# A change to a kernel

A Trainium2 kernel in raw Bass for eight cores. Each change is traced through the code before it is run; then its result is given, and at the end why.

## The inputs

From the reference program:

~~~python
D_MODEL = 1024
BATCH = 16
SEQ = 256
DEPTH = 2
DEC_BATCH = 4
DEC_SEQ = 2048
GRID_W = 64
N_DIR = 2
S5_WIDTH = D_MODEL // 2
S5_GROUP_CH = 16
S5_GROUPS = S5_WIDTH // S5_GROUP_CH
S5_STATE = 64
GLA_WIDTH = D_MODEL // 2
GLA_HEADS = 4
GLA_DV = GLA_WIDTH // GLA_HEADS
GLA_DK = GLA_DV // 2
GLA_KEY_WIDTH = GLA_HEADS * GLA_DK
GLA_GATE_RANK = 16
GLA_GATE_NORM = 16.0
GLA_CHUNK = 32
EPS = 1e-6
IN_WIDTHS = (S5_WIDTH, S5_WIDTH, GLA_KEY_WIDTH, GLA_KEY_WIDTH, GLA_WIDTH, GLA_WIDTH, GLA_GATE_RANK, D_MODEL, D_MODEL)
D_IN = sum(IN_WIDTHS)
def setup_inputs(seed: int = 0) -> dict:
    key = jax.random.key(seed)
    ks = jax.random.split(key, 32)
    nrm = lambda i, shape, s=1.0: s * jax.random.normal(ks[i], shape, jnp.float32)
    d = D_MODEL
    lam_im_base = math.pi * jnp.arange(S5_STATE, dtype=jnp.float32)
    return {
        'x_prompt': nrm(0, (BATCH, SEQ, d)),
        'x_sample': nrm(1, (DEC_BATCH, DEC_SEQ, d)),
        'c': nrm(2, (DEC_BATCH, d)),
        'state_s5_re': nrm(3, (DEC_BATCH, DEPTH, N_DIR, S5_GROUPS, S5_STATE), 0.3),
        'state_s5_im': nrm(4, (DEC_BATCH, DEPTH, N_DIR, S5_GROUPS, S5_STATE), 0.3),
        'state_gla': nrm(5, (DEC_BATCH, DEPTH, N_DIR, GLA_HEADS, GLA_DK, GLA_DV), 0.3),
        'c_ctx': nrm(6, (d,)),
        'norm_g': 1.0 + nrm(7, (DEPTH, d), 0.02),
        'w_mod': nrm(8, (DEPTH, d, 3 * d), d ** -0.5),
        'b_mod': nrm(9, (DEPTH, 3 * d), 0.02),
        'w_in': nrm(10, (DEPTH, d, D_IN), d ** -0.5),
        'gla_wg_up': nrm(11, (DEPTH, N_DIR, GLA_GATE_RANK, GLA_KEY_WIDTH), GLA_GATE_RANK ** -0.5),
        'gla_bg': nrm(12, (DEPTH, N_DIR, GLA_KEY_WIDTH), 0.1),
        'gla_norm_g': 1.0 + nrm(13, (DEPTH, GLA_WIDTH), 0.02),
        's5_lam_re': -0.5 + nrm(14, (DEPTH, N_DIR, S5_GROUPS, S5_STATE), 0.01),
        's5_lam_im': lam_im_base + nrm(15, (DEPTH, N_DIR, S5_GROUPS, S5_STATE), 0.01),
        's5_log_dt': jax.random.uniform(ks[16], (DEPTH, N_DIR, S5_GROUPS), jnp.float32,
                                        math.log(1e-3), math.log(1e-1)),
        's5_b_re': nrm(17, (DEPTH, S5_GROUPS, S5_STATE, S5_GROUP_CH), (2 * S5_GROUP_CH) ** -0.5),
        's5_b_im': nrm(18, (DEPTH, S5_GROUPS, S5_STATE, S5_GROUP_CH), (2 * S5_GROUP_CH) ** -0.5),
        's5_c_re': nrm(19, (DEPTH, S5_GROUPS, S5_GROUP_CH, S5_STATE), S5_STATE ** -0.5),
        's5_c_im': nrm(20, (DEPTH, S5_GROUPS, S5_GROUP_CH, S5_STATE), S5_STATE ** -0.5),
        's5_d': nrm(21, (DEPTH, S5_WIDTH)),
        'w_glu': nrm(22, (DEPTH, S5_WIDTH, S5_WIDTH), S5_WIDTH ** -0.5),
        'b_glu': nrm(23, (DEPTH, S5_WIDTH), 0.02),
        'w_pa': nrm(24, (DEPTH, S5_WIDTH, d), S5_WIDTH ** -0.5),
        'w_pb': nrm(25, (DEPTH, GLA_WIDTH, d), GLA_WIDTH ** -0.5),
        'w_o': nrm(26, (DEPTH, d, d), d ** -0.5),
        'final_norm_g': 1.0 + nrm(27, (d,), 0.02),
    }
~~~

## The kernel

This version passes the check below. Parts that the changes do not touch are left out, as marked.

~~~python
import math
import numpy as np
from contextlib import ExitStack
import concourse.bass as bass
import concourse.mybir as mybir
from concourse.bass_utils import run_bass_kernel_spmd
F32 = mybir.dt.float32
BF16 = mybir.dt.bfloat16
I32 = mybir.dt.int32
AF = mybir.ActivationFunctionType
ALU = mybir.AluOpType
AP = bass.AP
D = 1024
DIN = 4624
DEPTH = 2
NSEG = 8
T = NSEG * 256
NT = T // 128
# ... lines 19 to 24 stand in the diff
TWO_PI = 2.0 * math.pi
class Stream:
    def __init__(self, sem, name, step, known):
        self.sem, self.name, self.step, self.n = sem, name, step, 0
        self.known = known
        self.at = {}
    def inc(self, ins, *key):
        self.n += self.step
        self.at[key] = self.n
        ins.then_inc(self.sem, self.step)
        return ins
    def value(self, key):
        if key in self.at:
            return self.at[key]
        return self.known[self.name][key] if self.known is not None else 1
class Eng:
# ... lines 41 to 43 left out
    def wait_ge(self, st, *key):
        v = st.value(key)
        if self.seen.get(st.name, 0) < v:
            self.i.wait_ge(st.sem, v)
            self.seen[st.name] = v
    def on(self, ins, st, *key):
        v = st.value(key)
        if self.seen.get(st.name, 0) < v:
            ins._wait_ge(st.sem, v)
            self.seen[st.name] = v
        return ins
def build(known=None):
# ... lines 56 to 58 left out
    def stream(name, step=1):
        streams[name] = Stream(es.enter_context(nc.semaphore(name)), name, step, known)
        return streams[name]
    pe, act, dve, pool, sp = Eng(nc.tensor), Eng(nc.scalar), Eng(nc.vector), Eng(nc.gpsimd), Eng(nc.sync)
# ... lines 63 to 75 left out
    wgu_d = din("gla_wg_up", [DEPTH, 2, 16, 256])
# ... lines 77 to 88 left out
    xs_d = nc.dram_tensor("xs_scr", [128, 8 * T], F32, kind="Internal")
    TB_Bt = [nc.dram_tensor("tb_bt%d" % l, [128, 16384], BF16, kind="Internal") for l in range(DEPTH)]
# ... lines 91 to 94 left out
    class Region:
        def __init__(self, start):
            self.top = start
        def __call__(self, name, cols, dt, parts=128):
            off = self.top
            self.top = off + (cols * size[dt] + 31) // 32 * 32
            return nc.alloc_sbuf_tensor_at(name, [parts, cols], dt, offset=off)
    def V(t, rowlen, off, dims, p0=0, np_=128):
        return AP(t, p0 * rowlen + off, [[rowlen, np_]] + [list(d) for d in dims])
# ... lines 104 to 111 stand in the diff
    onesD = keep("onesD", 128, BF16)
    onesH = keep("onesH", 128, BF16)
    maskTz = keep("maskTz", 256, F32)
    mask4 = keep("mask4", 512, F32)
    maskc = keep("maskc", T, BF16)
    flags = keep("flags_sb", 2, F32)
    condT = keep("condT", 8, F32)
    scond = keep("scond", 8, BF16)
    modv = keep("modv", 24, F32)
    gs = keep("gs", 8, F32)
    gate_l = keep("gate_l", 8, F32)
    fng = keep("fng", 8, F32)
    eps_t = keep("eps_t", 1, F32)
    kk = keep("kk", NK, F32)
    kki = keep("kki", NK, I32)
    vecs = [keep("vecs%d" % l, 44, F32) for l in range(DEPTH)]
    PH = keep.top
# ... lines 129 to 149 left out
    wo = r("wo", 8192, BF16)
# ... lines 151 to 201 left out
    CR = r("CR", 512, F32)
# ... lines 203 to 207 left out
    Eb = r("Eb", 8192, BF16)
    U8 = Xb = bufB
    yT = Ut
# ... lines 211 to 217 stand in the diff
    VT = r("VT", NT * 256, BF16)
    LSP = [r("LSP%d" % d, T, F32) for d in range(2)]
    CS = [r("CS%d" % d, T, F32) for d in range(2)]
    TOT = [r("TOT%d" % d, NT, F32) for d in range(2)]
    EBL = [r("EBL%d" % d, NT, F32) for d in range(2)]
    EBF = [r("EBF%d" % d, NT, F32) for d in range(2)]
    QE = [r("QE%d" % d, T, BF16) for d in range(2)]
    KE = [r("KE%d" % d, T, BF16) for d in range(2)]
    KET = [r("KET%d" % d, NT * 128, BF16) for d in range(2)]
    SH = [r("SH%d" % d, NT * 128, BF16) for d in range(2)]
    PM = [r("Pm%d" % i, 512, BF16) for i in range(4)]
    TS = [r("Tst%d" % i, 128, F32) for i in range(4)]
    SX = [r("Sx%d" % i, 128, F32) for i in range(4)]
    GEXT = [r("gext%d" % d, 128, F32) for d in range(2)]
    OSQ = [r("osq%d" % i, 512, BF16) for i in range(2)]
    ors = r("ors", 512, F32)
    ORL = r("orl", 512, F32)
    ORS = [r("ors%d" % i, 512, F32) for i in range(2)]
    PS = [es.enter_context(nc.psum_tensor("ps%d" % i, [128, 512], F32)) for i in range(8)]
    PSB = [p.bitcast(BF16) for p in PS]
    def hTs(kt, t0, n):
        return hT[:, kt * T + t0: kt * T + t0 + n]
# ... lines 240 to 247 stand in the diff
    s_pos = stream("pos")
    s_posa = stream("posa")
    s_xin = [stream("xin_%d" % i, 16) for i in range(2)]
# ... lines 251 to 281 left out
    s_so = stream("s5_out", 16)
# ... lines 283 to 290 left out
    s_lv = stream("glu_v")
    s_wgu = stream("wgu_in", 16)
    s_gp = stream("gla_p")
# ... lines 294 to 298 left out
    s_lgm = stream("lg_mm")
# ... lines 300 to 303 left out
    s_gx = [stream("gext_%d" % d, 16) for d in range(2)]
    s_sm = stream("st_mm")
    s_sv = stream("st_v")
    s_sa = stream("st_a")
    s_so2 = [stream("gla_out%d" % i, 16) for i in range(4)]
# ... lines 309 to 313 left out
    s_ov = stream("o_v")
# ... lines 315 to 317 left out
    s_mm = stream("mg_mm")
# ... lines 319 to 325 left out
    blocks = []
# ... lines 327 to 330 left out
    for l in range(DEPTH):
# ... lines 332 to 343 left out
        for part, (wp, mcol) in enumerate(((w_pa_d, 2576), (w_pb_d, 3600))):
            for b in range(4):
                wblk("p%d" % part, l, b, wp, 4, b * 256, 256)
                wblk("m%d" % part, l, b, w_in_d, 8, mcol + b * 256, 256)
                if l + 1 < DEPTH:
                    k = part * 4 + b
                    for i in range(k * 12 // 8, (k + 1) * 12 // 8):
                        wblk("mod", l + 1, i, w_mod_d, 8, i * 256, 256)
        for b in range(4):
            wblk("wo", l, b, w_o_d, 8, b * 256, 256)
    order = {(n, l, i): wi for wi, (n, l, i, *_) in enumerate(blocks)}
    ring = {}
    for key in order:
        if key[0] != "wo":
            ring[key] = len(ring)
    ring_key = {v: k for k, v in ring.items()}
    def w_shape(name, l, i):
        _, _, _, w, kt, c0, n = blocks[order[(name, l, i)]]
# ... lines 362 to 368 stand in the diff
        if name == "u":
            return s_um, (l, 15)
        if name == "ga":
            return s_gam, (l, i * 2 + 1, NTT - 1)
        if name == "glu":
            return s_lm, (l, 3, NTT - 1)
        if name == "gl":
            return s_glm, (l, NTT - 1)
        if name in ("q", "k"):
            return s_qm, (l, i, name, NTT - 1)
        if name == "v":
            return s_qm, (l, i, "v", NT - 1)
# ... lines 381 to 417 stand in the diff
        s_const.inc(g.memset(ones_f[:], 1.0), "ones")
        g.memset(onesD[:], 1.0 / 1024.0)
        g.memset(onesH[:], 1.0 / 128.0)
# ... lines 421 to 438 left out
    def pool_tables(l):
# ... lines 440 to 461 left out
            re, im = r2, i2
        pool.wait_ge(s_par, "all")
        for comp in range(2):
# ... lines 465 to 481 stand in the diff
        s_par.inc(s.dma_start(out=condT[:], in_=cond_d.ap()), "cond")
        s_par.inc(s.dma_start(out=fng[:], in_=fng_d.ap()), "fng")
        for l in range(DEPTH):
            s_par.inc(s.dma_start(out=vecs[l][:], in_=vec_d.ap()[l]), "all" if l == 1 else "v0")
        sp_tab_params(0)
    def sp_tab_params(l):
        t, s = TAB[l], sp.i
        if l == 1:
            sp.wait_ge(s_ov, 0, 1, 1, NTT - 1)
# ... lines 491 to 496 left out
    def sp_tab_in_store(l, b, i):
        jq, d, n = b // 2, b % 2, b * 2 + i
        sp.wait_ge(s_ta, l, "stg", b, i)
        dst = AP(TB_Bt[l], (jq * 4 + i * 2) * 1024 + d * 128, [[16384, 128], [256, 8], [1, 128]])
# ... lines 501 to 509 left out
    def tables_end(eng, l):
        for d in range(2):
            eng.wait_ge(s_tst[d], l, 7, d)
            eng.wait_ge(s_tgo[d], l, 6 + d)
            eng.wait_ge(s_tzo[d], l, 2 + d)
        eng.wait_ge(s_tao, l)
        eng.wait_ge(s_tp, l, "AA")
        eng.wait_ge(s_tm, l, "Z", 7, 1)
    def sp_x(tt):
# ... lines 519 to 521 left out
        src = V(x_d, 8 * T, tt * 512, [[T, 8], [1, 512]])
        s_xin[tt % 2].inc(sp.i.dma_start(out=V(XT[tt % 2], 4096, 0, [[512, 8], [1, 512]]), in_=src), tt)
    def sp_xs(tt):
        sp.wait_ge(s_xadd, tt)
        dst = V(xs_d, 8 * T, tt * 512, [[T, 8], [1, 512]])
        s_xst[tt % 2].inc(sp.i.dma_start(out=dst, in_=V(XT[tt % 2], 4096, 0, [[512, 8], [1, 512]])), tt)
    def sp_tables_in(l):
        s = sp.i
        tables_end(sp, l)
# ... lines 531 to 539 left out
        s_tin.inc(s.dma_start(out=Bt[:], in_=TB_Bt[l].ap()), l)
        s_tin2.inc(s.dma_start(out=AAs[:], in_=TB_A[l].ap()), l, 0)
        s_tin2.inc(s.dma_start(out=EX[:], in_=s5ext_d.ap()[l]), l)
        s_tin3.inc(s.dma_start(out=Tz[:], in_=TB_Tz[l].ap()), l, 0)
    def sp_tables_in2(l):
        sp.wait_ge(s_xm, l, 15)
        for d in range(2):
            s_tin3.inc(sp.i.dma_start(out=GT[d][:], in_=TB_GT[l][d].ap()), l, 1 + d)
# ... lines 548 to 558 stand in the diff
                sp.wait_ge(s_lv, l, 3, NTT - 1)
            else:
                sp.wait_ge(s_sv, l, c - 1, "T", 0, d)
                sp.wait_ge(s_sa, l, c - 1, 0, d)
            s_gx[d].inc(sp.i.dma_start(out=GEXT[d][:], in_=glaext_d.ap()[l, d, c]), l, c)
    def sp_gla_out(l, c, k, d):
        si = 2 * d + (k // 2) % 2
        sp.wait_ge(s_gp, l, c, k, d)
        s_so2[si].inc(sp.i.dma_start(out=glao_d.ap()[l, k // 2, d, c], in_=SX[si][:]), l, c, k, d)
    def sp_xo(l, tt):
# ... lines 569 to 572 left out
        elif l == 0:
            sp.wait_ge(s_xst[tt], NTT - 2 + tt)
            tables_end(sp, 1)
        else:
            sp.wait_ge(s_mm, l, 1, 0, 0, 0)
        src = V(xs_d, 8 * T, tt * 512, [[T, 8], [1, 512]])
        s_xo[tt % 2].inc(sp.i.dma_start(out=V(XO[tt % 2], 4096, 0, [[512, 8], [1, 512]]), in_=src), l, tt)
    def sp_xos(l, tt):
# ... lines 581 to 585 left out
        dst = V(y_d if last else xs_d, 8 * T, tt * 512, [[T, 8], [1, 512]])
        s_xos[tt % 2].inc(sp.i.dma_start(out=dst, in_=V(XO[tt % 2], 4096, 0, [[512, 8], [1, 512]])), l, tt)
    def pe_mod(l, b):
        wv = pe_w("mod", l, b)
        pe.wait_ge(s_scond)
        if b == 0 and l == 1:
            pe.wait_ge(s_lgv, 0, 1, 1, "KE")
            pe.wait_ge(s_ov, 0, 1, 1, NTT - 1)
        for oc in range(2):
# ... lines 595 to 603 left out
        s_mod.inc(dve.i.tensor_tensor(modv[:], PS[7][:, 0:24], vecs[l][:, 0:24], ALU.add), l, "mod")
        s_mod.inc(dve.on(dve.i.scalar_tensor_tensor(gs[:], modv[:, 8:16], 1.0, vecs[l][:, 24:32], ALU.add, ALU.mult), s_mod, l, "mod"), l, "gs")
# ... lines 606 to 621 left out
    def act_norm_out(l, tt, xt):
        act.wait_ge(s_nx, l, tt)
        act.wait_ge(s_mod, l, "gs")
        for c in range(8):
            ins = act.i.activation(hTs(c, tt * 512, 512), xt[:, c * 512:(c + 1) * 512], AF.Identity, bias=modv[:, c:c + 1], scale=gs[:, c:c + 1])
# ... lines 627 to 630 left out
    def dve_pos():
        dve.wait_ge(s_posa, "freq")
        for c in range(4):
            ins = dve.i.tensor_scalar(pang[:, c * NP:(c + 1) * NP], pidx[:, 2:2 + NP], freq[:, (c % 2):(c % 2) + 1],
# ... lines 635 to 640 left out
    def dve_range(st, key, t1, t2, ang):
        st.inc(dve.i.tensor_scalar(t1, ang, 1.0 / TWO_PI, MAGIC, ALU.mult, ALU.add), *key, 1)
        dve.wait_ge(st, *key, 1)
        st.inc(dve.i.tensor_scalar(t1, t1, -MAGIC, None, ALU.add), *key, 2)
        dve.wait_ge(st, *key, 2)
        st.inc(dve.i.scalar_tensor_tensor(t2, t1, -TWO_PI, ang, ALU.mult, ALU.add), *key, 3)
        dve.wait_ge(st, *key, 3)
        st.inc(dve.i.tensor_scalar(t2, t2, -math.pi, math.pi, ALU.max, ALU.min), *key)
    def dve_x(tt):
# ... lines 650 to 652 left out
        for h in range(2):
            xv = V(xt, 4096, h * 2048, [[512, 4], [64, 8], [1, 64]])
            if h == 0:
                pv = V(pet, 4 * NP, tt * 8, [[NP, 4], [1, 8], [0, 64]])
            else:
                pv = V(pet, 4 * NP, NROW, [[NP, 4], [0, 8], [1, 64]])
            ins = dve.i.tensor_tensor(xv, xv, pv, ALU.add)
        s_xadd.inc(ins, tt)
    def dve_tables(l):
# ... lines 662 to 665 left out
        if l == 1:
            dve.wait_ge(s_ov, 0, 1, 1, NTT - 1)
# ... lines 668 to 670 left out
        for comp, dst in ((0, t.lrd), (1, t.th)):
# ... lines 672 to 709 left out
        def cmul(key, o_re, o_im, a_re, a_im, b_re, b_im, q1, q2, neg):
# ... lines 711 to 719 left out
            dve.wait_ge(s_tv, l, *key)
# ... lines 721 to 768 left out
    def act_tables(l):
        t = TAB[l]
        if l == 1:
            act.wait_ge(s_ov, 0, 1, 1, NTT - 1)
# ... lines 773 to 780 left out
        for b in range(-1, 8):
            for i in range(2):
                if b >= 0:
# ... lines 784 to 787 left out
                    for comp in range(2):
                        ins = act.i.copy(V(t.stg[n % 2], 1024, comp * 64, [[256, 4], [128, 2], [1, 64]]), V(PSB[6], 1024, comp * 128, [[256, 4], [64, 2], [1, 64]]))
# ... lines 790 to 794 left out
    def pe_tables(l):
        t = TAB[l]
        for _ in range(3):
            yield
        for b in range(-1, 8):
            for i in range(2):
                if b >= 0:
# ... lines 802 to 817 left out
                    p0, hin = i * 64, 1 - d
# ... lines 819 to 828 left out
        for _ in range(3):
# ... lines 830 to 841 left out
        s_tao.inc(sp.i.dma_start(out=TB_A[l].ap(), in_=TAB[l].AA[:]), l)
    def step(gen, n=1):
        for _ in range(n):
            next(gen, None)
    def drain(gen):
        for _ in gen:
            pass
    def pe_u(l):
# ... lines 850 to 866 left out
        for gb in range(8):
            pe.wait_ge(s_uea, l, 14)
            pe.wait_ge(s_uev, l, 15)
            for gi in range(8):
                mm = pe.i.transpose(PSB[gb][:, gi * 128:(gi + 1) * 128], U8[:, (gb * 8 + gi) * 128:(gb * 8 + gi + 1) * 128], ident_b[:])
            s_utm.inc(mm, l, gb)
    def u8_out(s):
        return V(U8, RL, s * 16, [[256, 32], [1, 16]])
    def s5_space(eng, l):
# ... lines 876 to 881 left out
        else:
            tables_end(eng, 0)
            eng.wait_ge(s_tv, 0, "tz", 7, 1)
            eng.wait_ge(s_nx, 0, NTT - 1)
            for tt in range(NTT):
                eng.wait_ge(s_xst[tt % 2], tt)
# ... lines 888 to 895 stand in the diff
            s_utea.inc(act.on(act.i.copy(Ut[:, gb * 1024:(gb + 1) * 1024], PSB[gb][:, 0:1024]), s_utm, l, gb), l, gb)
    def dve_u(l):
# ... lines 898 to 900 left out
        for gb in range(1, 8, 2):
            s_utev.inc(dve.on(dve.i.tensor_copy(Ut[:, gb * 1024:(gb + 1) * 1024], PSB[gb][:, 0:1024]), s_utm, l, gb), l, gb)
# ... lines 903 to 933 left out
    def dve_chain(l):
# ... lines 935 to 941 left out
        if l == 1:
            dve.wait_ge(s_so, 0)
# ... lines 944 to 960 left out
        for k in range(7):
            here = both(CR, 512, k, 263 - 2 * k, [[128, 2], [8, 16]])
            swap = both(CR, 512, k + 128, 263 - 2 * k, [[-128, 2], [8, 16]])
            nxt = both(CR, 512, k + 1, 261 - 2 * k, [[128, 2], [8, 16]])
# ... lines 965 to 976 left out
    def act_chain(l):
        for q in range(16):
            act_ga(l, q)
        for i in range(16):
            cur = CR if i == 0 else E[(i - 1) % 2]
            w = ("cr", 7) if i == 0 else ("two", i - 1)
            s_cc.inc(act.on(act.i.copy(V(Eb, RL, i * 64, [[1024, 8], [32 + (15 - 2 * i) * 64, 2], [1, 32]]), V(cur, 512, 0, [[1, 8], [256, 2], [8, 32]])), s_cv, l, "t2x", w, i), l, i)
    def pe_ga(l):
        for q in range(16):
            oc, tt = q // 4, q % 4
            wv = pe_w("ga", l, oc // 2)
# ... lines 988 to 991 left out
            for kt in range(8):
                mm = pe.i.matmul(PS[q % 8][:], wv[:, kt, (oc % 2) * 128:(oc % 2 + 1) * 128], hTs(kt, tt * 512, 512), start=(kt == 0), stop=(kt == 7))
# ... lines 994 to 1003 stand in the diff
    def pe_y(l):
        pe.wait_ge(s_tin3, l, 2)
# ... lines 1006 to 1054 left out
    def pe_glu(l):
        wv = pe_w("glu", l, 0)
        pe.wait_ge(s_yte, l, 3, 1)
        for q in range(16):
            oc, tt = q // 4, q % 4
# ... lines 1060 to 1064 left out
    def act_glu(l):
        for q in range(16):
            oc, tt = q // 4, q % 4
            act.wait_ge(s_lm, l, oc, tt)
            if q >= 2:
                act.wait_ge(s_lv, l, (q - 2) // 4, (q - 2) % 4)
            s_la.inc(act.i.activation(sgtA[q % 2][:], PS[q % 8][:], AF.Sigmoid, bias=vecs[l][:, 32 + oc:33 + oc], scale=1.0), l, oc, tt)
    def dve_glu(l):
        for q in range(16):
            oc, tt = q // 4, q % 4
            o = oc * T + tt * 512
            sg_ = sgtA[q % 2]
            s_lv.inc(dve.on(dve.i.tensor_tensor(sg_[:], yT[:, o:o + 512], sg_[:], ALU.mult), s_la, l, oc, tt), l, "t", q)
            s_lv.inc(dve.on(dve.i.tensor_tensor(ya[:, o:o + 512], ya[:, o:o + 512], sg_[:], ALU.mult), s_lv, l, "t", q), l, oc, tt)
    def pe_gla_in(l):
        wv = pe_w("gl", l, 0)
        for tt in range(NTT):
            pe.wait_ge(s_la, l, 2 + tt // 4, tt % 4)
            for kt in range(8):
                mm = pe.i.matmul(PS[tt][0:16, :], wv[:, kt, :], hTs(kt, tt * 512, 512), start=(kt == 0), stop=(kt == 7))
# ... lines 1085 to 1094 stand in the diff
        if c == 1:
            pe.wait_ge(s_oa, l, 0, 1, NTT - 1, "rt")
            pe.wait_ge(s_ov, l, 0, 1, NTT - 1)
        for which in ("q", "k"):
            wv = pe_w(which, l, c)
            for tt in range(NTT):
# ... lines 1101 to 1105 left out
                for kt in range(8):
                    mm = pe.i.matmul(PS[g][:], wv[:, kt, :], hTs(kt, tt * 512, 512), start=(kt == 0), stop=(kt == 7))
# ... lines 1108 to 1110 left out
        for n in range(NT):
# ... lines 1112 to 1117 left out
            for kt in range(8):
                mm = pe.i.matmul(PS[n % 8][:, 0:256], hTs(kt, n * 128, 128), wv[:, kt, :], start=(kt == 0), stop=(kt == 7))
            s_qm.inc(mm, l, c, "v", n)
    def act_qkv(l, c):
        if c == 1:
# ... lines 1123 to 1142 stand in the diff
                b = tt * 2 + d
                pe.wait_ge(s_qe, l, c, "v", 8 + b)
                o = d * 256 + c * 128
                mm = pe.i.matmul(PS[b][:], wgu[0:16, o:o + 128], GL[0:16, tt * 512:(tt + 1) * 512], start=True, stop=True)
                s_lgm.inc(mm, l, c, d, tt)
# ... lines 1148 to 1156 left out
    def act_prep(l, c):
# ... lines 1158 to 1160 left out
        if c == 0:
            act.wait_ge(s_lv, l, 3, NTT - 1)
        else:
            for d in range(2):
                act.wait_ge(s_lgv, l, 0, d, "KE")
                act.wait_ge(s_sv, l, 0, "T", NT - 1, d)
                act.wait_ge(s_gp, l, 0, NT - 1, d)
            act.wait_ge(s_om, l, 0, 1, NTT - 1)
        for tt in range(NTT):
# ... lines 1170 to 1178 left out
    def dve_prep(l, c):
# ... lines 1180 to 1185 left out
        else:
            dve.wait_ge(s_lv, l, 3, NTT - 1)
# ... lines 1188 to 1204 left out
    def pe_state(l, c):
        pe.wait_ge(s_qe, l, c, "v", NT - 1)
        for k in range(NT):
            for d in range(2):
# ... lines 1209 to 1211 left out
                if k >= 2:
                    pe.wait_ge(s_sv, l, c, "T", k - 2, d)
# ... lines 1214 to 1219 left out
    def dve_state(l, c):
        v = dve.i
        for d in range(2):
            if c == 1:
                dve.wait_ge(s_sa, l, 0, NT - 1, d)
            s_sv.inc(dve.on(v.tensor_scalar(EBF[d][:], EBL[d][:], flags[:, 1:2], None, ALU.mult), s_lga, l, c, d, "ebl"), l, c, "EBF", d)
            dve.wait_ge(s_sv, l, c, "EBF", d)
        for k in range(NT):
            for d in range(2):
                n = k if d == 0 else NT - 1 - k
                b = 4 + (2 * k + d) % 4
                Tc, Tn = TS[d * 2 + k % 2], TS[d * 2 + (k + 1) % 2]
                pv = n - 1 if d == 0 else n + 1
                dve.wait_ge(s_sm, l, c, k, d)
                if k >= 2:
                    dve.wait_ge(s_sa, l, c, k - 1, d)
                    if k % 2 == 0:
                        dve.wait_ge(s_gp, l, c, k - 1, d)
                elif c == 1:
                    dve.wait_ge(s_gp, l, 0, NT - 1, d)
                if k == 0:
                    s_sv.inc(dve.on(v.tensor_tensor(Tn[:], PS[b][:, 0:128], GEXT[d][:], ALU.add), s_gx[d], l, c), l, c, "T", k, d)
                else:
# ... lines 1243 to 1262 stand in the diff
            h2, tt = items[i]
            for half in range(2):
                b = (i * 2 + half) % 4
# ... lines 1266 to 1277 left out
        pe.wait_ge(s_sa, l, c, NT - 1, 0)
        pe.wait_ge(s_sa, l, c, NT - 1, 1)
        for d in range(2):
            pe.wait_ge(s_sv, l, c, "T", NT - 1, d)
        scores(0)
        for i, (h2, tt) in enumerate(items):
# ... lines 1284 to 1286 left out
            if i >= 2:
                pe.wait_ge(s_ov, l, c, items[i - 2][0], items[i - 2][1])
# ... lines 1289 to 1301 left out
    def act_out(l, c):
        items = [(h2, tt) for h2 in range(2) for tt in range(NTT)]
        for i, (h2, tt) in enumerate(items):
# ... lines 1305 to 1313 left out
            if i >= 2:
                act.wait_ge(s_ov, l, c, *items[i - 2])
            s_oa.inc(act.i.activation(ORS[i % 2][:], ORL[:], AF.Exp, scale=-0.5), l, c, h2, tt, "rt")
    def dve_out(l, c):
# ... lines 1318 to 1326 left out
        for i, (h2, tt) in enumerate(items):
# ... lines 1328 to 1332 left out
            s_ov.inc(v.scalar_tensor_tensor(yb[:, o:o + 512], PS[4 + i % 2][:], vecs[l][:, 40 + h:41 + h], ORS[i % 2][:], ALU.mult, ALU.mult), l, c, h2, tt)
    def pe_gb(l):
        pe.wait_ge(s_oa, l, 1, 1, NTT - 1, "rt")
        pe.wait_ge(s_ov, l, 1, 1, NTT - 1)
        for q in range(16):
            oc, tt = q // 4, q % 4
            wv = pe_w("gb", l, oc // 2)
            if q >= 8:
                pe.wait_ge(s_gba, l, (q - 8) // 4, (q - 8) % 4)
            for kt in range(8):
                mm = pe.i.matmul(PS[q % 8][:], wv[:, kt, (oc % 2) * 128:(oc % 2 + 1) * 128], hTs(kt, tt * 512, 512), start=(kt == 0), stop=(kt == 7))
            s_gbm.inc(mm, l, oc, tt)
    GBT = [PM[0], PM[1]]
# ... lines 1346 to 1355 stand in the diff
            s_gba.inc(act.i.activation(GBT[q % 2][:], PS[q % 8][:], AF.Silu), l, oc, tt)
    def dve_gb(l):
        for q in range(16):
            oc, tt = q // 4, q % 4
            o = oc * T + tt * 512
            s_gbv.inc(dve.on(dve.i.tensor_tensor(yb[:, o:o + 512], yb[:, o:o + 512], GBT[q % 2][:], ALU.mult), s_gba, l, oc, tt), l, oc, tt)
    MERGE = [(part, b, oc2, tt) for part in range(2) for b in range(4) for oc2 in range(2) for tt in range(NTT)]
    def mod_of(part, b):
        k = part * 4 + b
        return range(k * 12 // 8, (k + 1) * 12 // 8)
    def pe_merge(l):
        tab = pe_tables(1) if l == 0 else iter(())
        pe.wait_ge(s_gbv, l, 3, NTT - 1)
        pe.wait_ge(s_gba, l, 3, NTT - 1)
        for q, (part, b, oc2, tt) in enumerate(MERGE):
            wp, wm = pe_w("p%d" % part, l, b), pe_w("m%d" % part, l, b)
            if q >= 2:
                pe.wait_ge(s_mv, l, *MERGE[q - 2])
            src = ya if part == 0 else yb
            b1, b2 = PS[(q % 2) * 2], PS[(q % 2) * 2 + 1]
            for kt in range(8):
                pe.i.matmul(b1[:], wm[:, kt, oc2 * 128:(oc2 + 1) * 128], hTs(kt, tt * 512, 512), start=(kt == 0), stop=(kt == 7))
            for kt in range(4):
                mm = pe.i.matmul(b2[:], wp[:, kt, oc2 * 128:(oc2 + 1) * 128], src[:, kt * T + tt * 512: kt * T + (tt + 1) * 512], start=(kt == 0), stop=(kt == 3))
            s_mm.inc(mm, l, part, b, oc2, tt)
            if l == 0:
                if q % 3 == 0:
                    step(tab)
                if (oc2, tt) == (1, NTT - 1):
                    for i in mod_of(part, b):
                        pe_mod(1, i)
        drain(tab)
# ... lines 1388 to 1406 stand in the diff
    def dve_merge(l):
        tab = dve_tables(1) if l == 0 else iter(())
# ... lines 1409 to 1412 left out
        for q, (part, b, oc2, tt) in enumerate(MERGE):
            ps2 = PS[(q % 2) * 2 + 1]
            o = (b * 2 + oc2) * T + tt * 512
            dve.wait_ge(s_ma, l, part, b, oc2, tt)
            if part == 0:
                s_mv.inc(dve.i.tensor_tensor(mg[:, o:o + 512], sg[:], ps2[:], ALU.mult), l, part, b, oc2, tt)
            else:
                if q > 32:
                    dve.wait_ge(s_mv, l, "add", q - 1)
                s_mv.inc(dve.i.tensor_tensor(tAb[:], sg[:], ps2[:], ALU.mult), l, part, b, oc2, tt)
                s_mv.inc(dve.on(dve.i.tensor_tensor(mg[:, o:o + 512], mg[:, o:o + 512], tAb[:], ALU.add), s_mv, l, part, b, oc2, tt), l, "add", q)
            if l == 0 and q % 3 == 0:
                step(tab)
        drain(tab)
        if l == 0:
            dve_mod(1)
    def pe_wo(l):
        if l == 0:
            pe.wait_ge(s_tv, 1, "tz", 7, 1)
            pe.wait_ge(s_ta, 1, "off", 7, 1)
        for tt in range(NTT + 1):
# ... lines 1434 to 1440 stand in the diff
                        pe.wait_ge(s_mv, l, "add", 63)
                    for kt in range(8):
                        mm = pe.i.matmul(PS[q % 6][:], wo[:, kt * 1024 + oc * 128: kt * 1024 + (oc + 1) * 128], mg[:, kt * T + tt * 512: kt * T + (tt + 1) * 512], start=(kt == 0), stop=(kt == 7))
                    s_wom.inc(mm, l, tt, oc)
            if tt >= 1:
                if tt >= 3:
                    pe.wait_ge(s_nrt, l + 1, tt - 3)
                elif l == 0:
                    pe.wait_ge(s_mod, 1, "mod")
                pe_norm(l + 1, tt - 1, sq1, 6 + (tt - 1) % 2)
    def dve_wo(l):
        for tt in range(NTT + 1):
            if tt < NTT:
                xo = XO[tt % 2]
                dve.wait_ge(s_xo[tt % 2], l, tt)
                for oc in range(8):
                    q = tt * 8 + oc
                    dve.wait_ge(s_wom, l, tt, oc)
                    xs = xo[:, oc * 512:(oc + 1) * 512]
                    s_wov.inc(dve.i.scalar_tensor_tensor(xs, PS[q % 6][:], gate_l[:, oc:oc + 1], xs, ALU.mult, ALU.add), l, tt, oc)
            if tt >= 1:
                if l == 0:
# ... lines 1463 to 1471 stand in the diff
            if tt >= 1:
                act.wait_ge(s_nmm, l + 1, tt - 1)
            act_norm_sq(l + 1, tt, xo, sq1)
# ... lines 1475 to 1477 left out
            else:
                act.wait_ge(s_nx, l + 1, tt)
                for c in range(8):
                    xs = xo[:, c * 512:(c + 1) * 512]
                    ins = act.i.activation(xs, xs, AF.Copy, scale=fng[:, c:c + 1])
# ... lines 1483 to 1505 stand in the diff
            if tt >= 1 and tt + 1 < NTT:
                sp_x(tt + 1)
        drain(tab)
# ... lines 1509 to 1548 stand in the diff
                sp_xos(l, tt)
                if tt + 2 < NTT:
                    sp_xo(l, tt + 2)
        for tt in range(NTT):
            sp.wait_ge(s_xos[tt % 2], DEPTH - 1, tt)
        for l in range(DEPTH):
            sp.wait_ge(s_so, l)
            for c in range(2):
# ... lines 1557 to 1580 stand in the diff
            pe_mod(0, b)
        tab = pe_tables(0)
        for tt in range(NTT):
# ... lines 1584 to 1586 left out
        drain(tab)
# ... lines 1588 to 1601 left out
            pe_wo(l)
    def prog_act():
        act.wait_ge(s_const, "all")
# ... lines 1605 to 1615 stand in the diff
            if tt >= 1:
                act.wait_ge(s_nmm, 0, tt - 1)
# ... lines 1618 to 1620 left out
        drain(tab)
        for l in range(DEPTH):
            act_u(l)
# ... lines 1624 to 1630 stand in the diff
                act_qkv(l, c)
                act_prep(l, c)
# ... lines 1633 to 1637 left out
    def prog_dve():
        dve.wait_ge(s_const, "all")
        dve_pos()
        tab = dve_tables(0)
        step(tab, 3)
# ... lines 1643 to 1645 left out
        for tt in range(NTT):
# ... lines 1647 to 1650 left out
        drain(tab)
# ... lines 1652 to 1672 left out
def make_core_inputs(inputs, core):
# ... lines 1674 to 1680 left out
    else:
        p0 = (core - 4) * 4
# ... lines 1683 to 1695 left out
    if is_sample:
        for comp, key in enumerate(("state_s5_re", "state_s5_im")):
            st = np.asarray(inputs[key][b], f)
            st = st.reshape(DEPTH, 2, 16, 2, 64)
            st = st.transpose(0, 3, 4, 1, 2).reshape(DEPTH, 128, 2, 16)
# ... lines 1701 to 1722 left out
def kernel(**inputs):
# ... lines 1724 to 1736 left out
    for c in range(8):
# ... lines 1738 to 1741 left out
        p0 = (c - 4) * 4
# ... lines 1743 to 1754 left out
~~~

## The check

Each version is built for the chip and then run in the instruction-level simulator with its race detector on. The run must end, and the outputs must be finite and agree with the reference within bounds. A version can fail by a data race, a semaphore race, a deadlock, NaN or inf, wrong values, a read of memory that it has not written, or a refusal by the build. The simulator fills memory that was never written with NaN and refuses most reads of bytes that still belong to an earlier tile.

## Change 1, to the kernel above

~~~diff
--- before.py
+++ after.py
@@ -19,6 +19,7 @@
 NTT = T // 512
 NR = T // 16
 NK = 24
+RING = 7
 NROW = T // 64
 NP = NROW + 64
 MAGIC = 12582912.0
@@ -104,8 +105,8 @@
     base = (nc.sbuf_base + 63) // 64 * 64
     keep = Region(base)
     hT = keep("hT", 8 * T, BF16)
-    WST = [keep("wst%d" % i, 2048, F32) for i in range(2)]
-    WBF = [keep("wbf%d" % i, 2048, BF16) for i in range(3)]
+    WBF = [keep("wbf%d" % i, 2048, BF16) for i in range(RING)]
+    wgu = keep("wgu", 512, BF16, parts=16)
     ident_f = keep("ident_f", 128, F32)
     ident_b = keep("ident_b", 128, BF16)
     ones_f = keep("ones_f", 128, F32)
@@ -211,7 +212,6 @@
     RL, UL = 8192, 8192
     r = Region(ya_r.top)
     GL = r("GL", T, BF16)
-    wgu = r("wgu", 512, BF16, parts=16)
     nbg = r("nbg", 4, F32)
     QF = r("QF", T, BF16)
     KF = r("KF", T, BF16)
@@ -240,8 +240,8 @@
     s_const = stream("const")
     s_par = stream("par", 16)
     s_par2 = [stream("par2_%d" % l, 16) for l in range(DEPTH)]
-    s_wst = [stream("wst_%d" % i, 16) for i in range(2)]
-    s_wbf = stream("wbf")
+    s_win = [stream("win_%d" % i, 16) for i in range(RING)]
+    s_wo = [stream("wo_in%d" % i, 16) for i in range(4)]
     s_scond = stream("scond")
     s_mod_mm = stream("mod_mm")
     s_mod = stream("mod")
@@ -362,7 +362,7 @@
         return w, kt, c0, n
     def w_view(name, l, i):
         w, kt, c0, n = w_shape(name, l, i)
-        return WBF[ring[(name, l, i)] % 3][:, 0:kt * n].rearrange("p (k n) -> p k n", k=kt)
+        return WBF[ring[(name, l, i)] % RING][:, 0:kt * n].rearrange("p (k n) -> p k n", k=kt)
     def w_end(name, l, i):
         if name == "mod":
             return s_mod_mm, (l, i)
@@ -381,37 +381,33 @@
         if name == "gb":
             return s_gbm, (l, i * 2 + 1, NTT - 1)
         return s_mm, (l, int(name[1]), i, 1, NTT - 1)
-    def sp_w(wi):
-        name, l, i, w, kt, c0, n = blocks[wi]
-        if wi >= 2:
-            sp.wait_ge(s_wbf, wi - 2)
-        dst = WST[wi % 2][:, 0:kt * n].rearrange("p (k n) -> p k n", k=kt)
-        src = w.ap()[l][:, c0:c0 + n].rearrange("(k p) n -> p k n", p=128)
-        with nc.allow_non_contiguous_dma(reason="weight block"):
-            s_wst[wi % 2].inc(sp.i.dma_start(out=dst, in_=src), wi)
-    cast_at = [0]
-    def act_w(name, l, i):
-        while cast_at[0] <= order[(name, l, i)]:
-            wi = cast_at[0]
-            cast_at[0] += 1
-            nm, ll, ii, w, kt, c0, n = blocks[wi]
-            act.wait_ge(s_wst[wi % 2], wi)
-            src = WST[wi % 2][:, 0:kt * n].rearrange("p (k n) -> p k n", k=kt)
+    issued = [0]
+    def pool_w(name, l, i):
+        while issued[0] <= order[(name, l, i)]:
+            nm, ll, ii, w, kt, c0, n = blocks[issued[0]]
+            issued[0] += 1
+            src = w.ap()[ll][:, c0:c0 + n].rearrange("(k p) n -> p k n", p=128)
             if nm == "wo":
                 if ii == 0:
-                    act.wait_ge(s_mm, ll, 1, 3, 1, NTT - 1)
+                    pool.wait_ge(s_mm, ll, 1, 3, 1, NTT - 1)
                     if ll == 0:
-                        tables_end(act, 1)
-                dst = V(wo, 8192, ii * 256, [[1024, 8], [1, 256]])
+                        tables_end(pool, 1)
+                dst, st = V(wo, 8192, ii * 256, [[1024, 8], [1, 256]]), s_wo[ii]
             else:
                 rj = ring[(nm, ll, ii)]
-                if rj >= 3:
-                    st, key = w_end(*ring_key[rj - 3])
-                    act.wait_ge(st, *key)
-                dst = WBF[rj % 3][:, 0:kt * n].rearrange("p (k n) -> p k n", k=kt)
-            s_wbf.inc(act.i.copy(dst, src), wi)
+                if rj >= RING:
+                    used, key = w_end(*ring_key[rj - RING])
+                    pool.wait_ge(used, *key)
+                dst, st = WBF[rj % RING][:, 0:kt * n].rearrange("p (k n) -> p k n", k=kt), s_win[rj % RING]
+            with nc.allow_non_contiguous_dma(reason="weight block"):
+                st.inc(pool.i.dma_start(out=dst, in_=src), nm, ll, ii)
+    def pool_wgu(l):
+        if l == 1:
+            pool.wait_ge(s_lgm, 0, 1, 1, NTT - 1)
+        with nc.allow_non_contiguous_dma(reason="small"):
+            s_wgu.inc(pool.i.dma_start(out=wgu.rearrange("r (d n) -> r d n", d=2), in_=wgu_d.ap()[l].rearrange("d r n -> r d n")), l)
     def pe_w(name, l, i):
-        pe.wait_ge(s_wbf, order[(name, l, i)])
+        pe.wait_ge(s_win[ring[(name, l, i)] % RING], name, l, i)
         return w_view(name, l, i)
     def pool_consts():
         g = pool.i
@@ -465,17 +461,6 @@
             op(g.tensor_scalar(V(t.AA, 256, 128 + comp * 16, dj), re, flags[:, 1:2], None, ALU.mult), "B", comp)
         op(g.tensor_scalar(V(t.AA, 256, 192, dj), im, flags[:, 1:2], -1.0, ALU.mult, ALU.mult), "B", 2)
         op(g.tensor_scalar(V(t.AA, 256, 208, dj), im, flags[:, 1:2], None, ALU.mult), "AA")
-    def pool_gla(l):
-        s_gp.inc(pool.on(pool.i.tensor_copy(wgu[:], ors[0:16, :]), s_wgu, l), l, "wgu")
-        for c in range(2):
-            for k in range(1, NT, 2):
-                for d in range(2):
-                    n = k if d == 0 else NT - 1 - k
-                    si = 2 * d + (k // 2) % 2
-                    if not (c == 0 and k < 4):
-                        j = c * 8 + k // 2 - 2
-                        pool.wait_ge(s_so2[si], l, j // 8, (j % 8) * 2 + 1, d)
-                    s_gp.inc(pool.on(pool.i.tensor_scalar(SX[si][:], TS[d * 2 + (k + 1) % 2][:], EBL[d][:, n:n + 1], None, ALU.mult), s_sv, l, c, "T", k, d), l, c, k, d)
     def sp_params():
         s = sp.i
         s_par.inc(s.dma_start(out=flags[:], in_=flags_d.ap()), "flags")
@@ -548,11 +533,6 @@
     def sp_s5_out(l):
         sp.wait_ge(s_cv, l, "end")
         s_so.inc(sp.i.dma_start(out=s5o_d.ap()[l], in_=E[1][:]), l)
-    def sp_wgu(l):
-        sp.wait_ge(s_lv, l, 3, NTT - 1)
-        dst = ors[0:16, :].rearrange("r (d n) -> r d n", d=2)
-        with nc.allow_non_contiguous_dma(reason="small"):
-            s_wgu.inc(sp.i.dma_start(out=dst, in_=wgu_d.ap()[l].rearrange("d r n -> r d n")), l)
     def sp_gext(l, c):
         for d in range(2):
             if c == 0:
@@ -888,8 +868,6 @@
             eng.wait_ge(s_hT, 0, NTT - 1)
     def act_u(l):
         s5_space(act, l)
-        act_w("u", l, 1)
-        act_w("ga", l, 0)
         for s in range(0, 16, 2):
             s_uea.inc(act.on(act.i.copy(u8_out(s), V(PS[s % 8], 512, 0, [[16, 32], [1, 16]])), s_um, l, s), l, s)
         for gb in range(0, 8, 2):
@@ -994,10 +972,6 @@
             s_gam.inc(mm, l, oc, tt)
     def act_ga(l, q):
         oc, tt = q // 4, q % 4
-        if q == 0:
-            act_w("ga", l, 1)
-        if q == 8:
-            act_w("glu", l, 0)
         act.wait_ge(s_gam, l, oc, tt)
         o = oc * T + tt * 512
         s_gae.inc(act.i.activation(ya[:, o:o + 512], PS[q % 8][:], AF.Silu), l, q)
@@ -1085,10 +1059,10 @@
             s_glm.inc(mm, l, tt)
     def act_gla_in(l):
         act.wait_ge(s_lv, l, 3, NTT - 1)
-        act_w("q", l, 0)
         for tt in range(NTT):
             s_gle.inc(act.on(act.i.copy(GL[0:16, tt * 512:(tt + 1) * 512], PS[tt][0:16, :]), s_glm, l, tt), l, tt)
     def dve_gla_in(l):
+        dve.wait_ge(s_so, l)
         s_nbg.inc(dve.i.tensor_scalar(nbg[:], vecs[l][:, 36:40], -1.0, None, ALU.mult), l)
     def pe_qkv(l, c):
         g = 0
@@ -1123,20 +1097,14 @@
             act.wait_ge(s_lgv, l, 0, 0, "KE")
             act.wait_ge(s_lgv, l, 0, 1, "KE")
             act.wait_ge(s_om, l, 0, 1, NTT - 1)
-        act_w("k", l, c)
         for tt in range(NTT):
             s_qe.inc(act.on(act.i.mul(QF[:, tt * 512:(tt + 1) * 512], PS[tt][:], 0.125), s_qm, l, c, "q", tt), l, c, "q", tt)
-        act_w("v", l, c)
         for tt in range(NTT):
             s_qe.inc(act.on(act.i.copy(KF[:, tt * 512:(tt + 1) * 512], PS[4 + tt][:]), s_qm, l, c, "k", tt), l, c, "k", tt)
-        if c == 0:
-            act_w("q", l, 1)
-        else:
-            act_w("gb", l, 0)
         for n in range(NT):
             s_qe.inc(act.on(act.i.copy(VT[:, n * 256:(n + 1) * 256], PS[n % 8][:, 0:256]), s_qm, l, c, "v", n), l, c, "v", n)
     def pe_prep(l, c):
-        pe.wait_ge(s_gp, l, "wgu")
+        pe.wait_ge(s_wgu, l)
         pe.wait_ge(s_gle, l, NTT - 1)
         for tt in range(NTT):
             for d in range(2):
@@ -1243,20 +1211,26 @@
                     keep_ = EBF[d] if k % 2 == 0 else EBL[d]
                     s_sv.inc(dve.on(v.scalar_tensor_tensor(Tn[:], Tc[:], keep_[:, pv:pv + 1], PS[b][:, 0:128], ALU.mult, ALU.add), s_sv, l, c, "T", k - 1, d), l, c, "T", k, d)
     def act_state(l, c):
-        for k in range(NT):
+        for k in range(NT + 1):
             for d in range(2):
                 n = k if d == 0 else NT - 1 - k
                 Tc = TS[d * 2 + k % 2]
                 pv = n - 1 if d == 0 else n + 1
-                dst = SH[d][:, n * 128:(n + 1) * 128]
                 if k == 0:
-                    act.wait_ge(s_gx[d], l, c)
-                    ins = act.i.copy(dst, GEXT[d][:])
-                else:
+                    s_sa.inc(act.on(act.i.copy(SH[d][:, n * 128:(n + 1) * 128], GEXT[d][:]), s_gx[d], l, c), l, c, k, d)
+                    continue
+                act.wait_ge(s_sv, l, c, "EBF", d)
+                act.wait_ge(s_sv, l, c, "T", k - 1, d)
+                if k < NT:
                     keep_ = EBF[d] if k % 2 == 0 else EBL[d]
-                    act.wait_ge(s_sv, l, c, "EBF", d)
-                    ins = act.on(act.i.activation(dst, Tc[:], AF.Copy, scale=keep_[:, pv:pv + 1]), s_sv, l, c, "T", k - 1, d)
-                s_sa.inc(ins, l, c, k, d)
+                    s_sa.inc(act.i.activation(SH[d][:, n * 128:(n + 1) * 128], Tc[:], AF.Copy, scale=keep_[:, pv:pv + 1]), l, c, k, d)
+                if k % 2 == 0:
+                    kp = k - 1
+                    si = 2 * d + (kp // 2) % 2
+                    if not (c == 0 and kp < 4):
+                        j = c * 8 + kp // 2 - 2
+                        act.wait_ge(s_so2[si], l, j // 8, (j % 8) * 2 + 1, d)
+                    s_gp.inc(act.i.activation(SX[si][:], Tc[:], AF.Copy, scale=EBL[d][:, pv:pv + 1]), l, c, kp, d)
     def pe_out(l, c):
         items = [(h2, tt) for h2 in range(2) for tt in range(NTT)]
         def scores(i):
@@ -1346,10 +1320,6 @@
     def act_gb(l):
         for q in range(16):
             oc, tt = q // 4, q % 4
-            if q == 0:
-                act_w("gb", l, 1)
-            if q == 8:
-                act_w("p0", l, 0)
             act.wait_ge(s_gbm, l, oc, tt)
             if q >= 2:
                 act.wait_ge(s_gbv, l, (q - 2) // 4, (q - 2) % 4)
@@ -1388,19 +1358,11 @@
     def act_merge(l):
         tab = act_tables(1) if l == 0 else iter(())
         for q, (part, b, oc2, tt) in enumerate(MERGE):
-            if (oc2, tt) == (0, 0):
-                act_w("m%d" % part, l, b)
-                if l == 0:
-                    for i in mod_of(part, b):
-                        if i != mod_of(part, b)[-1]:
-                            act_w("mod", 1, i)
             act.wait_ge(s_mm, l, part, b, oc2, tt)
             if q >= 1:
                 act.wait_ge(s_mv, l, *MERGE[q - 1])
             s_ma.inc(act.i.activation(sg[:], PS[(q % 2) * 2][:], AF.Sigmoid), l, part, b, oc2, tt)
             if l == 0:
-                if (oc2, tt) == (1, NTT - 1):
-                    act_w("mod", 1, mod_of(part, b)[-1])
                 if q % 3 == 0:
                     step(tab)
         drain(tab)
@@ -1434,7 +1396,7 @@
             if tt < NTT:
                 for oc in range(8):
                     q = tt * 8 + oc
-                    pe.wait_ge(s_wbf, order[("wo", l, oc // 2)])
+                    pe.wait_ge(s_wo[oc // 2], "wo", l, oc // 2)
                     if q >= 6:
                         pe.wait_ge(s_wov, l, (q - 6) // 8, (q - 6) % 8)
                     else:
@@ -1463,9 +1425,6 @@
                     dve.wait_ge(s_xos[(tt - 1) % 2], l, tt - 1)
                 dve_norm(l + 1, tt - 1, XO[(tt - 1) % 2], rstd1)
     def act_wo(l):
-        act_w("wo", l, 3)
-        if l == 0:
-            act_w("u", 1, 0)
         for tt in range(NTT):
             xo = XO[tt % 2]
             act.wait_ge(s_wov, l, tt, 7)
@@ -1483,23 +1442,19 @@
                 s_fin.inc(ins, l, tt)
     def prog_pool():
         pool_consts()
+        pool_w("mod", 0, 7)
+        pool_wgu(0)
         pool_tables(0)
         for l in range(DEPTH):
-            pool_gla(l)
+            pool_w("m0", l, 0)
             if l == 0:
-                pool.wait_ge(s_ov, 0, 1, 1, NTT - 1)
+                pool_wgu(1)
                 pool_tables(1)
+            pool_w("wo", l, 3)
     def prog_sp():
         sp_params()
-        wi = 0
         sp_x(0)
         sp_x(1)
-        while blocks[wi][0] == "mod":
-            sp_w(wi)
-            wi += 1
-        for _ in range(2):
-            sp_w(wi)
-            wi += 1
         tab = sp_tables(0)
         for tt in range(NTT):
             sp_xs(tt)
@@ -1509,40 +1464,18 @@
         for l in range(DEPTH):
             sp_tables_in(l)
             tab = sp_tables(1) if l == 0 else iter(())
-            def weights(name, i):
-                nonlocal wi
-                while wi <= order[(name, l, i)]:
-                    sp_w(wi)
-                    wi += 1
-            weights("ga", 1)
             sp_tables_in2(l)
-            weights("glu", 0)
             sp_s5_out(l)
-            weights("gl", 0)
-            weights("q", 0)
-            sp_wgu(l)
             sp_gext(l, 0)
-            weights("q", 1)
             for c in range(2):
                 for k in range(1, NT, 2):
                     for d in range(2):
                         sp_gla_out(l, c, k, d)
                 if c == 0:
                     sp_gext(l, 1)
-                    weights("gb", 0)
-            weights("m0", 0)
             if l == 0:
                 sp_tab_params(1)
-                drain_units(tab, lambda: wi, sp_w, l)
-                wi = order[("wo", l, 3)] + 1
-            else:
-                while wi <= order[("wo", l, 3)]:
-                    sp_w(wi)
-                    wi += 1
-            if l + 1 < DEPTH:
-                sp_w(wi)
-                sp_w(wi + 1)
-                wi += 2
+                drain(tab)
             sp_xo(l, 0)
             sp_xo(l, 1)
             for tt in range(NTT):
@@ -1557,24 +1490,6 @@
                 for k in range(1, NT, 2):
                     for d in range(2):
                         sp.wait_ge(s_so2[2 * d + (k // 2) % 2], l, c, k, d)
-    def drain_units(tab, at, load, l):
-        wi = at()
-        for q, (part, b, oc2, tt) in enumerate(MERGE):
-            stop = -1
-            if (oc2, tt) == (0, 0):
-                stop = order[("mod", l + 1, mod_of(part, b)[-1])] - 1
-            if (oc2, tt) == (1, 0):
-                nxt = part * 4 + b + 1
-                stop = order[("p%d" % (nxt // 4), l, nxt % 4)] if nxt < 8 else order[("wo", l, 1)]
-            while wi <= stop:
-                load(wi)
-                wi += 1
-            if q % 3 == 0:
-                step(tab)
-        drain(tab)
-        while wi <= order[("wo", l, 3)]:
-            load(wi)
-            wi += 1
     def prog_pe():
         pe.wait_ge(s_const, "all")
         for b in range(12):
@@ -1605,11 +1520,8 @@
         act.wait_ge(s_par, "all")
         s_scond.inc(act.i.activation(scond[:], condT[:], AF.Silu))
         act_pos()
-        act_w("mod", 0, 2)
         tab = act_tables(0)
         step(tab, 3)
-        act_w("mod", 0, 11)
-        act_w("u", 0, 0)
         for tt in range(NTT):
             xt = XT[tt % 2]
             act.wait_ge(s_xadd, tt)
@@ -1624,7 +1536,6 @@
             act_x(l)
             act_chain(l)
             act_y(l)
-            act_w("gl", l, 0)
             act_glu(l)
             act_gla_in(l)
             for c in range(2):
~~~

### Trace

1. Hunks in order.
- `RING = 7` is added. `WST` (2 × 2048 F32) goes, `WBF` grows from 3 to 7, and `wgu` moves into `keep`.
- The later `wgu` allocation goes, so `nbg`, `QF` and everything after them slide down 1024 bytes relative to `GL`.
- `s_wst` and `s_wbf` become `s_win[7]` and `s_wo[4]`. `w_view` uses modulo 7.
- `sp_w` and `act_w` become `pool_w` (a casting DMA on gpsimd) and `pool_wgu`. `pe_w` waits on `s_win`.
- `pool_gla` and `sp_wgu` go. `act_state` takes over the `SX` writes and the `s_gp` increments.
- `dve_gla_in` gains a wait on `s_so`. `pe_prep` waits on `s_wgu`. All `act_w` calls are removed.
- `pe_wo` waits on `s_wo`. `prog_pool` and `prog_sp` are reordered, and `drain_units` goes.

2. Space in `keep`. `WST` gave back 2 × 8192 = 16384 bytes. Four more `WBF` cost 4 × 4096 = 16384. `wgu` costs 1024. `PH` therefore rises by 1024 bytes. The GLA region loses 1024, so its end stays where it was, while the other regions above `PH` rise by 1024. The total cannot be formed from the printed lines, and the growth is small.

3. Is the new DMA legal? It reads F32 DRAM and writes BF16 SBUF. The Trainium skill's DMA page ties a cast to SWDGE, which is the gpsimd queue used here. The destination `[128, kt, n]` takes its partitions from dim 0. `wo` via `V(wo, 8192, ii * 256, [[1024, 8], [1, 256]])` covers columns kt·1024 + ii·256, which is what `pe_wo` reads. `wgu` has 16 partitions × 512, read as `wgu[0:16, o:o + 128]` with o = d·256 + c·128; this matches the r, d, n rearrangement.

4. Ring semaphores. rj = 0..6 are issued freely. rj = 7 waits on `w_end(ring_key[0])` = `s_mod_mm, (0, 0)`, then increments `s_win[0]` to 32. PE waited for 16 there before that matmul, so the second increment cannot be confused with the first. A middle trip behaves alike: `m0`(0,0) counts back over p0, gb1, gb0, v1, k1, q1 to v0, and waits on `s_qm (0,0,"v",15)`. The keys `nm, ll, ii` match `pe_w`'s `name, l, i`. `s_wo[ii]` rises once per layer, and layer 1's issue waits on `s_mm` of layer 1, long after PE consumed layer 0's value. Every slot keeps one DMA in flight.

5. `wgu` for layer 1: `pool.wait_ge(s_lgm, 0, 1, 1, NTT - 1)`. In `pe_prep` d runs inside tt, so (d=1, tt=3) is the last matmul of c=1, and the overwrite follows every read. `s_wgu` reaches 32 only after PE used 16. `pe_prep` waits on `s_wgu` before reading.

6. Does `act_state` still write the same `SX`? The old code at k used `TS[d*2 + (k+1)%2]` and column n(k). The new code at k = kp + 1 has `Tc = TS[d*2 + k%2]`, the same tile. For d=0, pv = k − 1 = kp. For d=1, n = 15 − k and pv = 16 − k = 15 − kp. First trip k=2: kp=1, columns 1 and 14. Last trip k=16: n = 16 or −1, pv = 15 or 0, and the `SH` write is skipped by `if k < NT`. The wait `s_sv, "T", k - 1` is T(kp). j = c·8 + kp//2 − 2 at c=1, kp=1 is 6, giving (0, 13), which is the previous user of that slot. The indices agree.

7. Can ACT and DVE now lock each other? At even k DVE waits on `s_sa(k-1)` and `s_gp(k-1)`. ACT produces `s_gp(k-1, d)` at its trip k, needing only T(k−1, d), which DVE issued one trip before. ACT's extra wait `s_so2` needs SP's `sp_gla_out`, which needs an earlier `s_gp` in the same c, k, d order. `sp_gext(l,1)` sits after the (0,15) outputs and needs only c=0 events. At k=16 ACT needs T(15), which waits on no later ACT event. No cycle forms. `TS` overwrite: T(kp) is overwritten at kp+2, after DVE's wait at kp+1 for `s_gp(kp)`.

8. `EBL` on ACT: ACT itself writes it, so a same-engine read needs a wait. `act.wait_ge(s_sv, l, c, "EBF", d)` precedes, and DVE took that after `s_lga "ebl"`. That closes it.

9. Prologue order on Pool. `pool_w("mod", 0, 7)` stops before mod 8..11, then `pool_tables(0)` runs. If it needed DVE steps that come after mod 11, it would hang. DVE and ACT each run `step(tab, 3)` before the norm loop, and `pe_tables` begins with three empty yields, so the setup phase looks like those three steps. Lines 440 to 461 are left out.

10. The same question in `pe_merge`, layer 0. p0 and m0 block 0 are issued before `pool_tables(1)`. mod(1,0) comes after it, and PE needs it after q=7. DVE and ACT step at q = 0, 3, 6, again three steps. So layer 1 has what the prologue has, and no hang is shown.

11. The removed `pool.wait_ge(s_ov, 0, 1, 1, NTT - 1)` before `pool_tables(1)`. Could Pool write TAB[1] too soon? `pool_wgu(1)` orders only after `s_lgm`. DVE and ACT tables of layer 1 both wait on that `s_ov`, so a Pool operation fed by them inherits the order. Pool's first operations are in left-out lines; this remains unproved.

12. `wo` written by Pool instead of ACT. Pool waits on `s_mm (l,1,3,1,3)` and, at layer 0, `tables_end(pool, 1)`. ACT's own table accesses used to be ordered by `tables_end(act, 1)`. Now they must still be covered by stores in `tables_end` (`s_tst`, `s_tzo`), which follow the staging writes. The last "off" operation's destination is left out.

13. `s_so`: `E[1]` is read by an SP DMA. The old ACT waits on `s_wst` are gone, and the DMA page says issue order is not completion order. The new wait stands before `nbg`, so anything that waits on `s_nbg` follows the store. `GL`, `QF`, `KF` and `VT` are written without it; whether they overlap `E[1]` depends on left-out allocations.

14. SP without weights: `sp_tab_params(1)` waits on `s_ov`, then `drain(tab)`. PE, ACT and DVE advance on Pool's weights and do not need SP's former interleaving.

15. Weighing. No printed line produces a certain fault. The index moves, ring semaphores and locks close. The riskiest new access is Pool's DMA into `wo`, ordered by `pool.wait_ge(s_mm, ll, 1, 3, 1, NTT - 1)` and `tables_end(pool, 1)`. A race from a lost ordering (steps 11 to 13) ranks first among the possible faults, then a hang around `pool_tables`. The forecast is a pass.

Verdict before the run: it passes the check (chance of passing: 70 in 100).

### Result

The version passed the check. It also gave the right result on a Trainium2 chip.

## Why change 1 passed

A near version failed with a data race:

~~~text
RaceCondition: Single-core race (core 0)
WRITE(KET1_198) without proper synchronization with prior op READ(E1_170) that updates s5_out to 16, but this WRITE only waited on s5_out >= 0. The prior op is SDMA packets on HWDGE queue of SP (qSPDynamicHW) engines 0,1,2,3,4,5,6,7,8,9,10,11,12,13,14,15 (#53 on engine 0).
Prior Instruction I-13558 :  SP DMACopy out=[dt.float32@s5o_set:[[512, 128], [1, 512]]] in=[dt.float32@E1_170_set:[[512, 128], [1, 512]]] queue=qSPDynamicHW mode=Copy oob_is_err=True cce_op=AluOpType.bypass single_packet=False ant_dge_precooked=True  update:S[s5_out]+=16
[cut]
~~~

From that version to this one:

~~~diff
--- before.py
+++ after.py
@@ -1063,4 +1063,5 @@
             s_gle.inc(act.on(act.i.copy(GL[0:16, tt * 512:(tt + 1) * 512], PS[tt][0:16, :]), s_glm, l, tt), l, tt)
     def dve_gla_in(l):
+        dve.wait_ge(s_so, l)
         s_nbg.inc(dve.i.tensor_scalar(nbg[:], vecs[l][:, 36:40], -1.0, None, ALU.mult), l)
     def pe_qkv(l, c):
~~~

The place where the near version broke is the export of the S5 state. `sp_s5_out` starts a DMA that reads `E[1]`, and the GLA phase later writes tiles laid over those bytes; the message names `KET1_198` against `E1_170`.

Before the change, SP issued the `gl` and `q` weight loads and `sp_wgu` after that store on the same queue, and `act_gla_in` waited through `act_w("q", l, 0)`. The `gl` and `q` loads span 128 partitions, so each uses all 16 engines. The Trainium skill's DMA page says a later descriptor's completion guarantees that earlier ones on that engine's queue have finished reading, so the full count of a later load covered the read of `E[1]`. This was likely the old protection.

The change moves the weights to Pool's queue and deletes `sp_wgu`. `sp_gext` still follows the store, but its wait comes in the state phase, after the prep that likely fills `KET`.

The near version has no other order: its write "only waited on s5_out >= 0". The one differing line, `dve.wait_ge(s_so, l)`, holds DVE until the store's full count. DVE's later writes, and engines waiting on its later increments, then follow the read. The deciding rule is the message's: the write must be ordered after the DMA's completion. The writer of `KET1` is not printed.

The trace in hindsight. The forecast was right. Step 13 decided it: it tied the removed `s_wst` waits to the `s_so` store and found the new wait, though step 15 named the `wo` DMA as the riskiest access instead. 

Steps 9 to 13 rested partly on left-out lines: Pool's first table operations, the "off" destination and the overlap of `E[1]` with `GL`, `QF`, `KF` and `VT`. The pass settles these for the simulator's detector: no race and no hang was reported. Step 4's ring order also leaned on unprinted block lines.

To carry over. When loads move from one DMA queue to another, check which buffers of earlier DMAs on the old queue were safe to overwrite only because a later load there was waited for, and find the explicit wait that replaces it.
